# A change to a kernel

A Trainium2 kernel in raw Bass. Each change is traced through the code before it is run; then its result is given, and at the end why.

## The inputs

From the reference program:

~~~python
D_MODEL = 2048
BATCH = 1
SEQ = 256
DEPTH = 2
HEAD_DIM = 64
A_Q_HEADS = D_MODEL // (2 * HEAD_DIM)
A_KV_HEADS = 2
A_WINDOW = 128
B_HEADS = D_MODEL // (2 * HEAD_DIM)
C_HEADS = D_MODEL // HEAD_DIM
C_PAIRS = ((128, 1), (512, 4), (2048, 16))
BLOCK = 128
D_FF = ((8 * D_MODEL // 3 + 255) // 256) * 256
N_EVEN = (DEPTH + 1) // 2
N_ODD = DEPTH // 2
EVEN_IN = (A_Q_HEADS + 2 * A_KV_HEADS + 3 * B_HEADS) * HEAD_DIM
EVEN_OUT = (A_Q_HEADS + B_HEADS) * HEAD_DIM
ODD_IN = 3 * C_HEADS * HEAD_DIM
ODD_OUT = C_HEADS * HEAD_DIM
RMS_EPS = 1e-6
kernel_name = 'hybrid_swa_sink_stickbreak_dilated'
_drawn_inputs = setup_inputs
def setup_inputs(seed: int = 0) -> dict:
    key = jax.random.key(seed)
    ks = jax.random.split(key, 15)
    def normal(k, shape, scale):
        return jax.random.normal(k, shape, jnp.float32) * scale
    out_scale = (2.0 * DEPTH) ** -0.5
    return {
        'x': normal(ks[0], (BATCH, SEQ, D_MODEL), 1.0),
        'attn_norm': 1.0 + normal(ks[1], (DEPTH, D_MODEL), 0.1),
        'ffn_norm': 1.0 + normal(ks[2], (DEPTH, D_MODEL), 0.1),
        'even_w_in': normal(ks[3], (N_EVEN, D_MODEL, EVEN_IN), D_MODEL ** -0.5),
        'even_q_norm': 1.0 + normal(ks[4], (N_EVEN, HEAD_DIM), 0.1),
        'even_k_norm': 1.0 + normal(ks[5], (N_EVEN, HEAD_DIM), 0.1),
        'even_sinks': normal(ks[6], (N_EVEN, A_Q_HEADS), 0.5),
        'even_w_out': normal(ks[7], (N_EVEN, EVEN_OUT, D_MODEL), EVEN_OUT ** -0.5 * out_scale),
        'odd_w_in': normal(ks[8], (N_ODD, D_MODEL, ODD_IN), D_MODEL ** -0.5),
        'odd_q_norm': 1.0 + normal(ks[9], (N_ODD, HEAD_DIM), 0.1),
        'odd_k_norm': 1.0 + normal(ks[10], (N_ODD, HEAD_DIM), 0.1),
        'odd_w_out': normal(ks[11], (N_ODD, ODD_OUT, D_MODEL), ODD_OUT ** -0.5 * out_scale),
        'ffn_w_gate': normal(ks[12], (DEPTH, D_MODEL, D_FF), D_MODEL ** -0.5),
        'ffn_w_up': normal(ks[13], (DEPTH, D_MODEL, D_FF), D_MODEL ** -0.5),
        'ffn_w_down': normal(ks[14], (DEPTH, D_FF, D_MODEL), D_FF ** -0.5 * out_scale),
    }
def setup_inputs(seed=0):
    import zlib
    import numpy as np
    out = dict(_drawn_inputs(seed))
    spreads = {}
    factors = {'even_q_norm': 6.21,
     'even_k_norm': 5.646,
     'even_sinks': 23.683,
     'odd_q_norm': 4.162,
     'odd_k_norm': 4.096}
    for name, (base, spread) in spreads.items():
        noise = np.random.default_rng([zlib.crc32(name.encode()), seed]).standard_normal(out[name].shape)
        drawn = base * np.exp(spread * noise) if base else spread * noise
        out[name] = __import__('jax').numpy.asarray(drawn.astype(out[name].dtype))
    for name, factor in factors.items():
        out[name] = (out[name] * factor).astype(out[name].dtype)
    return out
~~~

## The kernel

This version passes the check below. Parts that the changes do not touch are left out, as marked.

~~~python
from contextlib import ExitStack, contextmanager
import numpy as np
import concourse.bass as bass
from concourse import mybir
F32 = mybir.dt.float32
F32R = mybir.dt.float32r
U16 = mybir.dt.uint16
ALU = mybir.AluOpType
ACT = mybir.ActivationFunctionType
AX_X = mybir.AxisListType.X
P = 128
HD = 64
GROUP = 8
NB = 512
CHUNK = 4 * NB
HALF = CHUNK // 2
RAW = 4
SPLIT = 4
AHEAD = 3
EPS = 1e-6
NEG = -1e30
PLAIN_Q, PLAIN_K = -1, -2
S384 = 3 * P
PAIRS = GROUP // 2
FOUR = (0, 1, 2, 3)
GROUPS_A = ((4, 7, 10, 13, 16, 19, 22, 25, 28, 31, 34, 37), (0, 1, 2, 3, None, 4, 5, 6, 7), 3)
FIRST_B = ((39, 42, 45, 48, 51, 54), FOUR, 2)
SLOTS24 = ((1, 5, 9, 13, 17, 21), FOUR, 2)
MERGE = 6
TURN_A = (8, 10, 11, 13, 16, 17, 19, 20)
TURN24 = (7, 9, 11, 13)
class Count:
    def __init__(self):
        self.c, self.per, self.i = 0, 0, None
    def past(self, n):
        return self.i is not None or self.c >= n
    def value(self, more=0, unit=1):
        at = (self.c + more) * unit
        return at if self.i is None else self.i * (self.per * unit) + at
    def slot(self, ring, more=0):
        assert self.per % ring == 0
        return (self.c + more) % ring
    def turn(self, ring, more=0, plus=0, unit=1):
        at = ((self.c + more) // ring + plus) * unit
        return at if self.i is None else self.i * (self.per // ring * unit) + at
class Counts:
    def __init__(self):
        self.half = Count()
        self.chunk = Count()
        self.x = Count()
        self.xT = Count()
        self.rms = Count()
        self.norm = Count()
        self.qkT = Count()
        self.pair = Count()
        self.hT = Count()
        self.kt = Count()
        self.sets = [Count(), Count()]
    @contextmanager
    def loop(self, eng, rounds, sets=(0, 0), **per):
        known = {"half": self.half, "chunk": self.chunk, "norm": self.norm, "qkT": self.qkT, "pair": self.pair,
                 "hT": self.hT, "kt": self.kt}
        every = [(v, per.get(k, 0)) for k, v in known.items()] + list(zip(self.sets, sets))
        start = [v.c for v, _ in every]
        with eng.Fori(0, rounds) as i:
            for v, k in every:
                v.i, v.per = (i, k) if k else (None, 0)
            yield i
            for (v, k), c in zip(every, start):
                assert v.c == c + k, (v.c, c, k)
                v.i, v.c, v.per = None, c + rounds * k, 0
def steps_at(slots, k, kind):
    at, pairs, lag = slots
    visit, later = [], []
    for i, t in enumerate(at):
        qk, mid, pv = (pairs[v] if 0 <= v < len(pairs) else None for v in (i, i - 1, i - lag))
        gone = sum(v is not None for v in pairs[:max(i - lag, 0)])
        if t == k:
            if kind == "stick":
                visit = [("mid", mid, gone), ("pv", pv, gone), ("qk", qk, gone), ("hi", pv, gone)]
            else:
                visit = [("pv", pv, gone), ("hi", pv, gone), ("qk", qk, gone)]
        if t + 1 == k:
            later += [("scale", qk, gone), ("lo", pv, gone)]
        if t + MERGE == k and kind == "soft":
            later += [("merge", qk, gone)]
    return [step for step in visit + later if step[1] is not None]
def make_constants(n_a, n_c):
    q = np.arange(P)[:, None]
    k = np.arange(P)[None, :]
    dist = np.concatenate([q - k, q + P - k, q - k], 1)
    in_a = (dist >= 0) & (dist < 128)
    count = (((dist >= 0) & (dist <= 128)).astype(int) + ((dist >= 0) & (dist % 4 == 0))
             + ((dist >= 0) & (dist % 16 == 0)))
    c_mask = np.where(count > 0, np.log(np.maximum(count, 1)), NEG)
    keep = np.concatenate([k > q, np.ones((P, P)), k > q], 1)
    parts = {
        "minus_dist": -np.maximum(dist, 0.0),
        "a_mask": np.where(in_a, 0.0, NEG),
        "b_keep": keep,
        "b_mask": np.where(keep > 0, 0.0, NEG),
        "ident": np.eye(P),
        "tri": np.where(q >= k, -1.0, 0.0),
        "ones": np.full((P, P), -1.0),
        "slopes": np.tile(np.concatenate([2.0 ** (-8.0 * np.arange(1, n_a + 1) / n_a),
                                          2.0 ** (-8.0 * np.arange(1, n_c + 1) / n_c)]), (P, 1)),
        "half": np.full((P, 16), -0.5),
    }
    return np.concatenate([v.astype(np.float32) for v in parts.values()], 1), \
        {n: v.shape[1] for n, v in parts.items()}, c_mask.astype(np.float32)
def decoder_kernel(nc, widths, x_in, attn_norm, ffn_norm, even_w_in, even_q_norm, even_k_norm, even_sinks,
                   even_w_out, odd_w_in, odd_q_norm, odd_k_norm, odd_w_out, w_gate, w_up, w_down,
                   consts, c_mask_in, out):
    _, SEQ, D = x_in.shape
    FF = w_gate.shape[2]
    MT = SEQ // P
    KT = D // P
    JB = D // NB
    FB = FF // NB
    FK = FF // P
    NA = even_sinks.shape[1]
    NC = D // HD
    CG = NC // GROUP
    assert MT == 2 and KT == 16 and JB == 4 and NA == 2 * GROUP and FF % NB == 0
    AQ, AK = NA * HD, 2 * HD
    OFF, at = {}, 0
# ... lines 127 to 129 left out
    BIG = ("minus_dist", "a_mask", "b_keep", "b_mask", "tri", "ones")
    CONSTS = len(widths) - 1 - len(BIG) + 8 + 1
    HALVES = 4 + 8 * 8 + 2 * 4 * 8 + 3 * CG * 8 + 2 * (2 * FB * 8 + FK * 2)
    BQ = AQ + 2 * AK
    with ExitStack() as ctx:
        def sb(name, shape, dt, stack=ctx):
            return stack.enter_context(nc.sbuf_tensor(name, shape, dt))
        def sem(name):
            return ctx.enter_context(nc.semaphore(name))
# ... lines 139 to 158 left out
        qT = sb("qT", [P, 4, SEQ], F32)
# ... lines 160 to 165 left out
        p_wordsT = sb("p_wordsT", [P, 2, 2, 2, S384], U16)
# ... lines 167 to 181 left out
        acc = [ctx.enter_context(nc.psum_tensor(f"acc{i}", [P, NB], F32)) for i in range(4)]
        work_all = ctx.enter_context(nc.psum_tensor("work", [P, 4, NB], F32))
        work = [work_all[:, i, :] for i in range(4)]
# ... lines 185 to 202 left out
        msq_ready = sem("msq_ready")
        rstd_ready = sem("rstd_ready")
        hsum_ready = sem("hsum_ready")
        hrstd_ready = sem("hrstd_ready")
        normed = sem("normed")
        qkT_done = sem("qkT_done")
        qkT_ready = sem("qkT_ready")
        s_done = sem("s_done")
        s_ready = sem("s_ready")
        p_made = sem("p_made")
        mid_done = sem("mid_done")
        pt_ready = sem("pt_ready")
        log_ready = sem("log_ready")
        mid_ready = sem("mid_ready")
        o_done = sem("o_done")
        ohi_ready = sem("ohi_ready")
        oT_ready = sem("oT_ready")
        words_ready = sem("words_ready")
        p_split = sem("p_split")
        p_turned = [sem(f"p_turned{i}") for i in range(2)]
        wordsT_loaded = sem("wordsT_loaded")
        hT_ready = sem("hT_ready")
        shi_ready = sem("shi_ready")
        slo_ready = sem("slo_ready")
        abs_ready = sem("abs_ready")
# ... lines 228 to 231 left out
        dist_added = sem("dist_added")
# ... lines 233 to 240 left out
        def xT_banks(j, pair):
            return (work[0:2], work[2:4], acc[0:2])[j % 2 if pair is None else pair]
        def heads_view(t):
            return t.rearrange("p m (h d) -> p (m h) d", d=HD)
        k_dup = k_nat[:, 0, :].rearrange("p (m n) -> p m n", m=MT)
        def score_banks(j, kind):
            b0 = 0 if kind == "soft" else 2 * (j % 2)
            return work_all[:, b0:b0 + 2, 0:S384]
        def out_banks(j, kind):
            b0 = 2 if kind == "soft" else 2 * (j % 2)
            return work_all[:, b0:b0 + 2, S384:NB]
        def both(t):
            return t.unsqueeze(1).broadcast_to([P, 2, S384])
        def taken_out(eng, n):
            for free, taken in zip(acc_free, n.sets):
                if taken.past(1):
                    eng.wait_ge(free, taken.value())
        def walk(eng, e):
            n = Counts()
            e.n = n
            norm_a = e.norm_a
            def half(**what):
                e.half(**what)
                n.half.c += 1
            def evacuate(dst, acc_set):
                e.evacuate(dst, acc_set)
                n.sets[acc_set].c += 1
            def xT(gain, j, needs=None, pair=None):
                e.xT(gain, j, needs, pair)
                n.xT.c += 1
            def norm_b(t):
                e.norm_b(t)
                n.norm.c += 1
            def qkT(src, dst, gain):
                e.qkT(src, dst, gain)
                n.qkT.c += 1
            def attend(slots, k, kind, kt0, layer_c=None, kv=None):
                for what, j, gone in steps_at(slots, k, kind):
                    e.attend(what, j, gone, kind, kt0, layer_c, kv)
                if k == slots[0][-1] + 1:
                    n.pair.c += sum(v is not None for v in slots[1])
            def block(acc_set, src=(xT_hi, xT_lo), extra=None, first=False, added=None):
                x0 = n.xT.c // JB * JB if n.xT.c % JB else n.xT.c - JB
                for k in range(8):
                    half(src=src, kts=(2 * k, 2 * k + 1), acc_set=acc_set, start=k == 0, stop=k == 7,
                         needs=(xT_ready, x0 + k // 2 + 1) if first else None, added=added)
                    if extra:
                        extra(k)
            def residual(banks):
                e.residual(banks)
                n.x.c += 1
            def down_residual(j, behind=0):
                e.down_residual(j, behind)
                n.x.c += 1
            def rms(step):
                if 0 <= step < JB:
                    e.squares(step)
                if step == JB:
                    e.rms()
                    n.rms.c += 1
# ... lines 301 to 326 left out
                def with_gate(k):
                    if k == 1:
                        xT(2 + layer, 3, x0)
                    rms(k - 2)
# ... lines 331 to 336 left out
                def hidden(j, k):
                    if k == 1:
                        e.hidden_words()
                    if k == 3:
                        e.hidden_turn()
                    if k == 7:
                        e.hidden(j)
                        n.hT.c += 1
                def ff_block(j, extra=None):
                    block(0, extra=lambda k: hidden(j, k))
                    e.gate(0)
                    n.sets[0].c += 1
                    block(1, extra=extra)
                    e.up(1)
                    n.sets[1].c += 1
                def stage(kt, slot):
                    e.stage(kt, slot)
                    n.kt.c += 1
# ... lines 355 to 357 left out
                def rows(at, tiles=4, start=False):
                    for t in range(tiles):
                        half(down=0, stage=t, start=start and t == 0)
                        if start:
                            hidden(FB - 1, 2 * t)
                        stage(at + t + 1, (t + 1) % 4)
                        half(down=1, stage=t, start=start and t == 0)
                        if start:
                            hidden(FB - 1, 2 * t + 1)
# ... lines 367 to 397 left out
            def with_a_queries(k):
                rms(k + 1)
                if k == 3:
                    e.evacuate_kv(1)
                    n.sets[1].c += 1
                if k == 4:
                    norm_a(k_dup)
                if k == 6:
                    norm_b(k_dup)
            block(0, extra=with_a_queries)
            evacuate(q_nat, 0)
            def layer0(t):
                if t == 0:
                    norm_a(q_nat)
                if t == 2:
                    norm_b(q_nat)
                if t == 3:
                    qkT(k_dup, kT, 1)
                    qkT(q_nat, qT, 0)
                attend(GROUPS_A, t, "soft", 0, 0, 0)
                if t == 9:
                    norm_a(q_nat)
                if t == 11:
                    norm_b(q_nat)
                if t == 16:
                    qkT(q_nat, qT, 0)
                if t == 17:
                    evacuate(q_nat, 0)
                if t == 38:
                    evacuate(v_nat, 0)
                    qkT(q_nat, qT, PLAIN_Q)
                    qkT(k_nat, kT, PLAIN_K)
                attend(FIRST_B, t, "stick", 8)
            block(1, extra=layer0)
            evacuate(q_nat, 1)
            block(0, extra=lambda k: layer0(8 + k))
            block(1, extra=lambda k: layer0(16 + k))
# ... lines 435 to 445 left out
            def with_queries(k):
                if k == 0:
                    down_residual(3, 1)
                if k == 1:
                    xT(1, 2, x0, pair=1)
                if k == 3:
                    xT(1, 3, x0 + 1, pair=0)
                rms(k - 2)
# ... lines 454 to 463 left out
                def at(t):
                    attend(SLOTS24, t, "soft", g * 4, slope0)
                    if t in (11, 19):
                        norm_a(q_nat if t == 11 else k_nat)
                    if t in (14, 22):
                        norm_b(q_nat if t == 14 else k_nat)
                    if t == 21:
                        qkT(q_nat, qT, 2)
# ... lines 472 to 482 left out
        def nothing(*args, **named):
            return None
        class Steps:
            def __init__(self, begin=nothing, first_split=nothing, half=nothing, evacuate=nothing,
                         evacuate_kv=nothing, xT=nothing, norm_a=nothing, norm_b=nothing, qkT=nothing,
                         attend=nothing, partial=nothing, residual=nothing, down_residual=nothing,
                         squares=nothing, rms=nothing, gate=nothing, up=nothing, hidden_words=nothing,
                         hidden_turn=nothing, hidden=nothing, stage=nothing):
                self.n, self.begin, self.first_split = None, begin, first_split
                self.half, self.evacuate, self.evacuate_kv, self.xT = half, evacuate, evacuate_kv, xT
                self.norm_a, self.norm_b, self.qkT, self.attend = norm_a, norm_b, qkT, attend
                self.partial, self.residual, self.down_residual = partial, residual, down_residual
                self.squares, self.rms = squares, rms
                self.gate, self.up, self.hidden, self.stage = gate, up, hidden, stage
                self.hidden_words, self.hidden_turn = hidden_words, hidden_turn
        block = ctx.enter_context(nc.Block())
        @block.sync
        def _(sp):
            n = Counts()
            def chunk(src, tiles=None):
                if n.chunk.past(RAW):
                    sp.wait_ge(lo_ready, n.chunk.value(1 - RAW, unit=2))
                s = n.chunk.slot(RAW)
                dst = raw[:, s, :]
                if tiles:
                    dst = dst.rearrange("p (t n) -> p t n", t=tiles)
                sp.dma_start(dst, src).then_inc(raw_loaded[s], 16)
                n.chunk.c += 1
            def columns(w, cols, which=range(KT // 4), turn=()):
                wv = w.rearrange("(c t p) n -> c p t n", t=4, p=P)
                for k in which:
                    chunk(wv[k][:, :, cols], 4)
                    if k in turn:
                        turn_weights()
            turned = Count()
            def turn_weights():
                turned.c += 1
                b = (turned.c - 1) % 2
                sp.wait_ge(p_split, turned.c)
                if turned.c > 2:
                    sp.wait_ge(pt_ready, turned.c - 2 + (NA // 2 if turned.c - 2 > NA // 2 else 0))
                sp.dma_start_transpose(p_wordsT[:, b, :, :, :].rearrange("p w h (k q) -> p (w h k) q", q=P),
                                       p_words[:, b, :, :, :].rearrange("p w h k -> p (w h k)")
                                       ).then_inc(p_turned[b], 16)
            def within(turns, first):
                return [t - first for t in turns if first <= t < first + 4]
            def out_projection(w, turns=()):
                for which in (range(3), [3]):
                    for j in range(JB):
                        first = 3 * j if len(which) == 3 else 12 + j
                        columns(w, slice(j * NB, (j + 1) * NB), which,
                                [k for i, k in enumerate(which) if first + i in turns])
            def feed_forward(layer):
                with n.loop(sp, FB, chunk=8) as j:
                    columns(w_gate[layer], bass.ds(j * NB, NB))
                    columns(w_up[layer], bass.ds(j * NB, NB))
                with n.loop(sp, FK // 4 - 1, chunk=4) as j:
                    for t in range(4):
                        chunk(w_down[layer][bass.ds(j * (4 * P) + t * P, P), :])
                for t in (FK - 4, FK - 3):
                    chunk(w_down[layer][t * P:(t + 1) * P, :])
                rest = w_down[layer][(FK - 2) * P:, :].rearrange("(t p) n -> p t n", p=P)
                for b in range(2):
                    chunk(rest[:, :, b * HALF:(b + 1) * HALF], 2)
            kv = even_w_in[0].rearrange("(c t p) n -> c p t n", t=8, p=P)
            for j in range(JB):
# ... lines 549 to 551 left out
                if j == 0:
                    sp.dma_start(ident[:, :], consts[:, OFF["ident"]:OFF["ident"] + P]).then_inc(gain_loaded, 16)
                if j in (0, JB - 1):
                    chunk(kv[j // 2][:, :, AQ:AQ + 2 * AK], 8)
            columns(even_w_in[0], slice(0, NB), range(2))
            for name in BIG:
                sp.dma_start(c[name][:, :], consts[:, OFF[name]:OFF[name] + widths[name]]).then_inc(big_loaded, 16)
            columns(even_w_in[0], slice(0, NB), range(2, KT // 4))
            for i, first in enumerate([NB] + [BQ + t * AQ + g * NB for g in range(2) for t in range(3)]):
                columns(even_w_in[0], slice(first, first + NB), turn=within(TURN_A, 4 * i))
            out_projection(even_w_out[0])
            feed_forward(0)
            sp.wait_ge(s_ready, 2 * PAIRS)
            sp.dma_start(c["a_mask"][:, :], c_mask_in).then_inc(mask_loaded, 16)
            for g in range(CG):
                turns = [t for t in TURN24 if t < 12 and g >= 1] + [t - 12 for t in TURN24 if t >= 12 and g >= 2]
# ... lines 568 to 571 left out
            for j in range(JB):
                for m in range(MT):
                    sp.wait_ge(result_ready, j * MT + m + 1)
                    sp.dma_start(out[0, m * P:(m + 1) * P, j * NB:(j + 1) * NB],
                                 x[:, m, j * NB:(j + 1) * NB]).then_inc(stored, 16)
            sp.wait_ge(stored, 16 * JB * MT)
        @block.gpsimd
        def _(pool):
            def begin():
                for name in widths:
                    if name not in BIG and name != "ident":
                        pool.dma_start(c[name][:, :],
                                       consts[:, OFF[name]:OFF[name] + widths[name]]).then_inc(const_loaded, 16)
                for col, g in enumerate((even_q_norm, even_k_norm, odd_q_norm, odd_k_norm)):
                    for r in range(2):
                        pool.dma_start(qk_gain[r * HD:(r + 1) * HD, col:col + 1],
                                       g.rearrange("a d -> d a")).then_inc(const_loaded, 16)
                pool.dma_start(sinks[:, :], even_sinks[0:1, :].broadcast_to([P, NA])).then_inc(const_loaded, 16)
                pool.wait_ge(const_loaded, 16 * CONSTS)
            def rms():
                pool.wait_ge(msq_ready, e.n.rms.value(1))
                pool.tensor_tensor(rstd[:, :], msq[:, :], c["half"][:, 0:MT], ALU.pow).then_inc(rstd_ready, 1)
            def norm_b(t):
                pool.wait_ge(hsum_ready, e.n.norm.value(1))
                w = GROUP if t is k_dup else MT * GROUP
                pool.tensor_tensor(hrstd[:, 0:w], hsum[:, 0:w], c["half"][:, 0:w], ALU.pow).then_inc(hrstd_ready, 1)
            e = Steps(begin=begin, rms=rms, norm_b=norm_b)
            walk(pool, e)
        @block.scalar
        def _(act):
            def split(more):
                n = e.n
                if n.half.i is None and n.half.c + more >= HALVES:
                    return
                s, r = n.half.slot(SPLIT, more), n.half.slot(2 * RAW, more)
                act.wait_ge(raw_loaded[r // 2], n.half.turn(2 * RAW, more, plus=1, unit=16))
                if n.half.i is not None or n.half.c + more >= SPLIT:
                    act.wait_ge(half_used, n.half.value(more + 1 - SPLIT))
                act.activation(w_hi[:, s, :], raw[:, r // 2, (r % 2) * HALF:(r % 2 + 1) * HALF],
                               ACT.Copy).then_inc(hi_ready, 1)
            def begin():
                for r, g in ((0, attn_norm), (2 * KT, ffn_norm)):
                    act.dma_start(s_buf[r:r + 2 * KT, 0, 0:P],
                                  g.rearrange("l (t p) -> (l t) p", p=P)).then_inc(gain_loaded, 16)
                act.preload_act_table_set("natural_log_exp_and_others")
                act.wait_ge(gainT_done, 1)
                act.activation(gains[:, :], work[3][:, 0:4 * KT], ACT.Copy).then_inc(gains_ready, 1)
                act.wait_ge(gains_ready, 1)
            def evacuate(dst, acc_set):
                n = e.n
                act.wait_ge(half_used, n.half.value())
                act.wait_ge(rstd_ready, n.rms.value())
                if dst is v_nat:
                    act.wait_ge(o_done, n.pair.value())
                elif n.qkT.past(1):
                    act.wait_ge(qkT_done, n.qkT.value())
                for m in range(MT):
                    last = act.activation(dst[:, m, :], acc[2 * acc_set + m][:, :], ACT.Copy, scale=rstd[:, m:m + 1])
                last.then_inc(acc_free[acc_set], 1)
            def evacuate_kv(acc_set):
                act.wait_ge(half_used, e.n.half.value())
                act.wait_ge(rstd_ready, 1)
                for m in range(MT):
                    for g in range(2):
                        for r in range(2):
                            act.activation(k_dup[:, m, (2 * g + r) * HD:(2 * g + r + 1) * HD],
                                           acc[2 * acc_set + m][:, g * HD:(g + 1) * HD], ACT.Copy,
                                           scale=rstd[:, m:m + 1])
                    last = act.activation(v_nat[:, m, 0:AK], acc[2 * acc_set + m][:, AK:2 * AK], ACT.Copy,
                                          scale=rstd[:, m:m + 1])
                last.then_inc(acc_free[acc_set], 1)
            def xT_high(gain, j, needs, pair):
                act.wait_ge(xT_done, e.n.xT.value(1))
                for t in range(4):
                    kt = 4 * j + t
                    last = act.activation(xT_hi[:, kt, :],
                                          xT_banks(j, pair)[t // 2][:, (t % 2) * SEQ:(t % 2 + 1) * SEQ],
                                          ACT.Copy, scale=gains[:, gain * KT + kt:gain * KT + kt + 1])
                last.then_inc(xhi_ready, 1)
            def squares(j):
# ... lines 652 to 662 left out
                last.then_inc(sumsq_ready, 1)
            def qkT(src, dst, gain):
                act.wait_ge(qkT_done, e.n.qkT.value(1))
                if e.n.qkT.c == 0 and e.n.qkT.i is None:
                    act.wait_ge(qgain_made, 1)
                banks = work[2:4] if dst is kT else work[0:2]
                if src is k_dup:
                    banks = banks[0:1]
                scale = {PLAIN_Q: HD ** -0.5, PLAIN_K: 1.0}[gain] if gain < 0 else qk_gain[:, gain:gain + 1]
                for b, bank in enumerate(banks):
                    last = act.activation(dst[:, 2 * b:2 * b + 2, :].rearrange("p a b -> p (a b)"), bank[:, :],
                                          ACT.Copy, scale=scale)
                last.then_inc(qkT_ready, 1)
            def attend(what, j, gone, kind, kt0, slope, kv):
                n = e.n
                pair = n.pair.value(j + 1)
                before = n.pair.value(j) if n.pair.past(1) or j else None
                if what == "hi":
                    act.wait_ge(o_done, pair)
                    dst = oT_hi[:, bass.ds(kt0 + j, 1), :].rearrange("p a (m q) -> p (a m) q", m=MT)
                    act.activation(dst, out_banks(j, kind), ACT.Copy).then_inc(ohi_ready, 1)
                soft = pair if kv is not None else pair - NA // 2
                if what == "merge":
                    b = (soft - 1) % 2
                    act.wait_ge(p_turned[b], 16 * ((soft + 1) // 2))
                    if before is not None:
                        act.wait_ge(o_done, before)
                    whole = t_buf[:, :, :].rearrange("p h k -> p (h k)").bitcast(U16).rearrange("p (n w) -> p n w", w=2)
                    for w in range(2):
                        last = act.activation(whole[:, :, w], p_wordsT[:, b, w, :, :].rearrange("p h k -> p (h k)"),
                                              ACT.Copy)
                    last.then_inc(pt_ready, 1)
                if (what, kind) == ("mid", "stick"):
                    act.wait_ge(s_ready, pair)
                    act.activation(p_buf[:, :, :], p_buf[:, :, :], ACT.Exp).then_inc(pt_ready, 1)
                if (what, kind) == ("qk", "soft"):
                    act.wait_ge(s_ready, pair)
                    if soft > 1:
                        act.wait_ge(p_split, soft - 1)
                    for b in range(2):
                        for m, (lo, hi) in enumerate(((0, P), (P, S384))):
                            last = act.activation(p_buf[:, b, lo:hi], s_buf[:, b, lo:hi], ACT.Exp,
                                                  bias=nmax[:, b, m:m + 1], accum_out=den[:, b, m:m + 1])
                        if kv is not None:
                            at = slope + 2 * j + b
                            last = act.activation(sink_e[:, b, :], nmax[:, b, :], ACT.Exp, bias=sinks[:, at:at + 1])
                    last.then_inc(p_made, 1)
                if (what, kind) == ("qk", "stick"):
                    act.wait_ge(s_done, pair)
                    act.wait_ge(mid_ready, before)
                    k = pair - NA // 2
                    act.activation(s_buf[:, :, :], score_banks(j, kind), ACT.Abs).then_inc(abs_ready, 1)
# ... lines 715 to 718 left out
            def gate(acc_set):
                n = e.n
                act.wait_ge(half_used, n.half.value())
                act.wait_ge(rstd_ready, n.rms.value())
                if n.sets[1].past(1):
                    act.wait_ge(acc_free[1], n.sets[1].value())
                for m in range(MT):
                    last = act.activation(silu_g[:, m, :], acc[2 * acc_set + m][:, :], ACT.Silu,
                                          scale=rstd[:, m:m + 1])
                last.then_inc(acc_free[acc_set], 1)
            def hidden_turn():
                n = e.n
                act.wait_ge(words_ready, n.hT.value(1))
                act.nop(nofuse=True)
                for w in range(2):
                    for m in range(MT):
                        act.dma_start_transpose(wordsT[:, w, :, m * P:(m + 1) * P],
                                                words[:, w, m, :]).then_inc(wordsT_loaded, 16)
            def stage(kt, t):
                n = e.n
                act.wait_ge(hT_ready, n.hT.value())
                if n.kt.past(4):
                    act.wait_ge(half_used, n.half.value(-4))
                act.activation(stage_hi[:, t, :], hT[:, bass.ds(kt, 1), :].rearrange("p a b -> p (a b)"),
                               ACT.Copy).then_inc(shi_ready, 1)
            e = Steps(begin=begin, first_split=split, half=lambda **w: split(AHEAD), evacuate=evacuate,
                      evacuate_kv=evacuate_kv, xT=xT_high, squares=squares, qkT=qkT, attend=attend,
# ... lines 746 to 748 left out
        def _(dve):
            def split(more):
                n = e.n
                if n.half.i is None and n.half.c + more >= HALVES:
                    return
                s, r = n.half.slot(SPLIT, more), n.half.slot(2 * RAW, more)
                dve.wait_ge(hi_ready, n.half.value(more + 1))
                dve.tensor_tensor(w_lo[:, s, :], raw[:, r // 2, (r % 2) * HALF:(r % 2 + 1) * HALF],
                                  w_hi[:, s, :].bitcast(F32), ALU.subtract).then_inc(lo_ready, 1)
            def first_split(k):
                if k < AHEAD - 1:
                    split(k)
            def evacuate_kv(acc_set):
                dve.wait_ge(const_loaded, 16 * CONSTS)
                for col in (0, 2):
                    last = dve.tensor_scalar(qk_gain[:, col:col + 1], qk_gain[:, col:col + 1], HD ** -0.5, None,
                                             ALU.mult)
                last.then_inc(qgain_made, 1)
            def xT_low(gain, j, needs, pair):
                dve.wait_ge(xhi_ready, e.n.xT.value(1))
                for t in range(4):
                    kt = 4 * j + t
                    last = dve.scalar_tensor_tensor(
                        out=xT_lo[:, kt, :], in0=xT_banks(j, pair)[t // 2][:, (t % 2) * SEQ:(t % 2 + 1) * SEQ],
                        scalar=gains[:, gain * KT + kt:gain * KT + kt + 1], in1=xT_hi[:, kt, :].bitcast(F32),
                        op0=ALU.mult, op1=ALU.subtract)
                last.then_inc(xT_ready, 1)
            def rms():
                k = e.n.rms.value(1)
                dve.wait_ge(sumsq_ready, k * JB)
                dve.tensor_reduce(msq[:, :], sumsq[:, :, :], AX_X, ALU.add).then_inc(sum_made, 1)
                dve.wait_ge(sum_made, k)
                dve.tensor_scalar(msq[:, :], msq[:, :], 1.0 / D, EPS, ALU.mult, ALU.add).then_inc(msq_ready, 1)
            def norm_a(t):
                k = e.n.norm.value(1)
                v = heads_view(t)
                w = v.shape[1]
                sqv = sq[:, :, :].rearrange("p m n -> p (m n)")[:, 0:w * HD].rearrange("p (h d) -> p h d", d=HD)
                taken_out(dve, e.n)
                dve.tensor_tensor(sqv, v, v, ALU.mult).then_inc(sq_made, 1)
                dve.wait_ge(sq_made, k)
                dve.tensor_reduce(hsum[:, 0:w], sqv, AX_X, ALU.add).then_inc(hsum_made, 1)
                dve.wait_ge(hsum_made, k)
                dve.tensor_scalar(hsum[:, 0:w], hsum[:, 0:w], 1.0 / HD, EPS, ALU.mult, ALU.add).then_inc(hsum_ready, 1)
            def norm_b(t):
                v = heads_view(t)
                w = v.shape[1]
                dve.wait_ge(hrstd_ready, e.n.norm.value(1))
                dve.tensor_tensor(v, v, hrstd[:, 0:w].unsqueeze(2).broadcast_to([P, w, HD]),
                                  ALU.mult).then_inc(normed, 1)
            def attend(what, j, gone, kind, kt0, slope, kv):
                n = e.n
                pair = n.pair.value(j + 1)
# ... lines 802 to 809 left out
                if (what, kind) == ("mid", "stick"):
                    dve.wait_ge(mid_done, pair - NA // 2)
                    dve.wait_ge(o_done, n.pair.value(j))
                    dve.tensor_tensor(p_buf[:, :, :], score_banks(j, kind), both(c["b_mask"][:, :]),
                                      ALU.add).then_inc(s_ready, 1)
                if (what, kind) == ("qk", "soft"):
# ... lines 816 to 818 left out
                    for b in range(2):
                        at = bass.ds(slope + 2 * j + b, 1)
                        last = dve.scalar_tensor_tensor(out=s_buf[:, b, :], in0=c["minus_dist"][:, :],
                                                        scalar=c["slopes"][:, at], in1=work[b][:, 0:S384],
                                                        op0=ALU.mult, op1=ALU.add)
                    last.then_inc(dist_added, 1)
                    if kv is None:
                        dve.wait_ge(mask_loaded, 16)
                    dve.wait_ge(dist_added, soft)
                    dve.nop(nofuse=True)
                    for b in range(2):
# ... lines 830 to 833 left out
                    last.then_inc(max_made, 1)
                    dve.wait_ge(max_made, soft)
                    if kv is None:
                        last = dve.tensor_scalar(nmax[:, :, :], smax[:, :, :], -1.0, None, ALU.mult)
# ... lines 838 to 843 left out
                if (what, kind) == ("scale", "soft"):
                    dve.wait_ge(p_made, soft)
                    if kv is not None:
                        dve.tensor_tensor(den[:, :, :], den[:, :, :], sink_e[:, :, :], ALU.add).then_inc(den_made, 1)
                        dve.wait_ge(den_made, pair)
                    dve.reciprocal(rden[:, :, :], den[:, :, :]).then_inc(rden_made, 1)
                    dve.wait_ge(rden_made, soft)
                    for b in range(2):
                        for m, (lo, hi) in enumerate(((0, P), (P, S384))):
# ... lines 853 to 857 left out
                    if soft > 2:
                        dve.wait_ge(p_turned[at], 16 * ((soft - 1) // 2))
                    parts = p_buf[:, :, :].rearrange("p h k -> p (h k)").bitcast(U16).rearrange("p (n w) -> p n w", w=2)
                    for w in range(2):
# ... lines 862 to 873 left out
            def partial(banks, j):
                n = e.n
                dve.wait_ge(half_used, n.half.value())
                dve.wait_ge(sumsq_ready, n.rms.value(unit=JB))
                for m in range(MT):
                    xs = x[:, m, j * NB:(j + 1) * NB]
                    last = dve.tensor_tensor(xs, banks[m][:, :], xs, ALU.add)
                last.then_inc(acc_free[j % 2], 1)
            def residual(banks):
                n = e.n
                j = n.x.c % JB
                dve.wait_ge(half_used, n.half.value())
                for s in range(2):
                    dve.wait_ge(acc_free[s], n.sets[s].value())
                for m in range(MT):
                    xs = x[:, m, j * NB:(j + 1) * NB]
                    last = dve.tensor_tensor(xs, banks[m][:, :], xs, ALU.add)
                last.then_inc(x_ready, 1)
# ... lines 892 to 908 left out
            def up(acc_set):
                n = e.n
                dve.wait_ge(half_used, n.half.value())
                dve.wait_ge(acc_free[0], n.sets[0].value())
                if n.hT.past(1):
                    dve.wait_ge(words_ready, n.hT.value())
                for m in range(MT):
                    last = dve.scalar_tensor_tensor(out=hid[:, m, :], in0=acc[2 * acc_set + m][:, :],
                                                    scalar=rstd[:, m:m + 1], in1=silu_g[:, m, :],
                                                    op0=ALU.mult, op1=ALU.mult)
                last.then_inc(acc_free[acc_set], 1)
            def hidden_words():
                n = e.n
                dve.wait_ge(acc_free[1], n.sets[1].value())
                if n.hT.past(1):
                    dve.wait_ge(wordsT_loaded, n.hT.value(unit=4 * 16))
                pairs = hid[:, :, :].rearrange("p m n -> p (m n)").bitcast(U16).rearrange("p (n w) -> p n w", w=2)
                for w in range(2):
                    last = dve.tensor_copy(words[:, w, :, :].rearrange("p m n -> p (m n)"), pairs[:, :, w])
                last.then_inc(words_ready, 1)
            def hidden(j):
                n = e.n
                dve.wait_ge(wordsT_loaded, n.hT.value(1, unit=4 * 16))
                pairs = hT[:, bass.ds(j * 4, 4), :].rearrange("p a q -> p (a q)").bitcast(U16)
                for w in range(2):
                    last = dve.tensor_copy(pairs.rearrange("p (n w) -> p n w", w=2)[:, :, w],
                                           wordsT[:, w, :, :].rearrange("p a q -> p (a q)"))
                last.then_inc(hT_ready, 1)
            def stage(kt, t):
                dve.wait_ge(shi_ready, e.n.kt.value(1))
                dve.tensor_tensor(stage_lo[:, t, :], hT[:, bass.ds(kt, 1), :].rearrange("p a b -> p (a b)"),
                                  stage_hi[:, t, :].bitcast(F32), ALU.subtract).then_inc(slo_ready, 1)
            e = Steps(first_split=first_split, half=lambda **w: split(AHEAD - 1), evacuate_kv=evacuate_kv, xT=xT_low,
                      rms=rms, norm_a=norm_a, norm_b=norm_b, attend=attend, partial=partial,
                      residual=residual, down_residual=down_residual, up=up, hidden_words=hidden_words,
                      hidden=hidden, stage=stage)
            walk(dve, e)
        @block.tensor
        def _(pe):
            def begin():
                pe.wait_ge(gain_loaded, 16 * 3)
                pe.transpose(work[3][:, 0:4 * KT], s_buf[0:4 * KT, 0, 0:P],
                             ident[0:4 * KT, 0:4 * KT]).then_inc(gainT_done, 1)
            def three(out_ps, x_hi, x_lo, wh, wl, start, stop):
                pe.matmul(out_ps, x_hi, wh, start=start, stop=False)
                pe.matmul(out_ps, x_hi, wl, start=False, stop=False)
                return pe.matmul(out_ps, x_lo, wh, start=False, stop=stop)
            def half(src=None, kts=None, acc_set=None, start=False, stop=False, width=NB, needs=None,
                     added=None, down=None, stage=None, staged_since=0):
                n = e.n
                s = n.half.slot(SPLIT)
                pe.wait_ge(lo_ready, n.half.value(1))
                if down is None:
                    if start and n.sets[acc_set].past(1):
                        pe.wait_ge(acc_free[acc_set], n.sets[acc_set].value())
                    if start and added is not None:
# ... lines 965 to 987 left out
            def four_by_two(src, banks, tiles=4):
                for t in range(tiles):
                    for m in range(MT):
                        at = (t % 2) * SEQ + m * P
                        last = pe.transpose(banks[t // 2][:, at:at + P], src(m, t), ident[:, :])
                return last
            def xT(gain, j, needs, pair):
                n = e.n
                if needs is None:
                    pe.wait_ge(x_loaded[j], 32)
                else:
                    pe.wait_ge(x_ready, needs)
                if n.xT.c >= 2:
                    pe.wait_ge(xT_ready, n.xT.c - 1)
                if n.xT.c == 1:
                    pe.wait_ge(gains_ready, 1)
                four_by_two(lambda m, t: x[:, m, (4 * j + t) * P:(4 * j + t + 1) * P],
                            xT_banks(j, pair)).then_inc(xT_done, 1)
            def qkT(src, dst, gain):
                n = e.n
                if gain < 0:
                    taken_out(pe, n)
                else:
                    pe.wait_ge(normed, n.norm.value())
                if dst is kT and n.pair.past(1):
                    pe.wait_ge(oT_ready, n.pair.value())
                banks = work[2:4] if dst is kT else work[0:2]
                four_by_two(lambda m, t: src[:, m, t * P:(t + 1) * P], banks,
                            2 if src is k_dup else 4).then_inc(qkT_done, 1)
            def attend(what, j, gone, kind, kt0, slope, kv):
                n = e.n
                pair = n.pair.value(j + 1)
                rows = [slice(b * HD, (b + 1) * HD) for b in range(2)]
                if what == "pv":
                    pe.wait_ge(pt_ready, pair)
                    if n.pair.past(1) or j:
                        pe.wait_ge(oT_ready, n.pair.value(j))
                    pt, o = t_buf if kind == "soft" else p_buf, out_banks(j, kind)
                    for k, m, first, stop in ((0, 1, True, False), (0, 0, True, True), (1, 1, False, True)):
                        for b in range(2):
                            h = 2 * (j % 4) + b if kv is None else j // 4
                            last = pe.matmul(o[rows[b], m, :], v_nat[:, k, h * HD:(h + 1) * HD],
                                             pt[:, b, (k + m) * P:(k + m + 1) * P], start=first, stop=stop)
                    last.then_inc(o_done, 1)
                if (what, kind) == ("mid", "stick"):
                    pe.wait_ge(mid_ready, pair)
                    pe.wait_ge(oT_ready, n.pair.value(gone))
                    banks = score_banks(j, kind)
                    for b in range(2):
                        pe.matmul(banks[:, b, :], c["tri"][:, :], t_buf[:, b, :], start=False, stop=False,
                                  skip_group_check=True)
                        last = pe.matmul(banks[:, b, P:SEQ], c["ones"][:, :], t_buf[:, b, SEQ:S384], start=False,
                                         stop=True, skip_group_check=True)
                    last.then_inc(mid_done, 1)
                if what == "qk" and j % PAIRS == 0:
                    pe.wait_ge(qkT_ready, n.qkT.value())
                    taken_out(pe, n)
                if (what, kind) == ("qk", "soft"):
                    soft = pair if kv is not None else pair - NA // 2
                    if soft > 1:
                        pe.wait_ge(dist_added, soft - 1)
                    key = j if kv is None else j // 4
                    for m, (lo, hi) in ((1, (P, S384)), (0, (0, P))):
                        for b in range(2):
                            last = pe.matmul(work[b][:, lo:hi], qT[rows[b], j % 4, m * P:(m + 1) * P],
                                             kT[rows[b], key, 0:hi - lo], start=True, stop=True)
                    last.then_inc(s_done, 1)
                if (what, kind) == ("qk", "stick"):
                    banks = score_banks(j, kind)
                    for b in range(2):
                        pe.matmul(banks[:, b, 0:SEQ], kT[rows[b], j, 0:P], qT[rows[b], j, :], start=True, stop=False,
                                  skip_group_check=True)
                    for b in range(2):
                        last = pe.matmul(banks[:, b, SEQ:S384], kT[rows[b], j, P:SEQ], qT[rows[b], j, P:SEQ],
                                         start=False, stop=False, skip_group_check=True)
                    last.then_inc(s_done, 1)
            e = Steps(begin=begin, half=half, xT=xT, qkT=qkT, attend=attend)
            walk(pe, e)
_INS = ['x', 'attn_norm', 'ffn_norm', 'even_w_in', 'even_q_norm', 'even_k_norm', 'even_sinks', 'even_w_out',
        'odd_w_in', 'odd_q_norm', 'odd_k_norm', 'odd_w_out', 'ffn_w_gate', 'ffn_w_up', 'ffn_w_down']
def kernel(**inputs):
# ... lines 1069 to 1075 left out
    for name, a in [(name, inputs[name]) for name in _INS] + [('consts', consts), ('c_mask', c_mask)]:
        a = _np.ascontiguousarray(a)
        arrays[f"in_{name}_dram"] = a
        args.append(nc.dram_tensor(f"in_{name}_dram", a.shape, _mybir.dt.from_np(a.dtype), kind="ExternalInput").ap())
    args.append(nc.dram_tensor("out_0_dram", inputs['x'].shape, _mybir.dt.float32, kind="ExternalOutput").ap())
# ... lines 1081 to 1084 left out
~~~

## The check

Each version is built for the chip and then run in the instruction-level simulator with its race detector on. The run must end, and the outputs must be finite and agree with the reference within bounds. A version can fail by a data race, a semaphore race, a deadlock, NaN or inf, wrong values, a read of memory that it has not written, or a refusal by the build. The simulator fills memory that was never written with NaN and refuses most reads of bytes that still belong to an earlier tile.

## Change 1, to the kernel above

~~~diff
--- before.py
+++ after.py
@@ -23,12 +23,11 @@
 S384 = 3 * P
 PAIRS = GROUP // 2
 FOUR = (0, 1, 2, 3)
-GROUPS_A = ((4, 7, 10, 13, 16, 19, 22, 25, 28, 31, 34, 37), (0, 1, 2, 3, None, 4, 5, 6, 7), 3)
-FIRST_B = ((39, 42, 45, 48, 51, 54), FOUR, 2)
-SLOTS24 = ((1, 5, 9, 13, 17, 21), FOUR, 2)
-MERGE = 6
-TURN_A = (8, 10, 11, 13, 16, 17, 19, 20)
-TURN24 = (7, 9, 11, 13)
+GROUPS_A = ((4, 7, 11, 14, 17, 21, 24, 27, 31, 34, 37), (0, 1, 2, 3, 4, 5, 6, 7), 3, 7)
+FIRST_B = ((39, 42, 45, 48, 51, 54), FOUR, 2, 0)
+SLOTS24 = ((1, 5, 9, 13, 17, 21), FOUR, 2, 6)
+TURN_A = (7, 9, 11, 12, 14, 16, 17, 19)
+TURN24 = (5, 7, 9, 11)
 class Count:
     def __init__(self):
         self.c, self.per, self.i = 0, 0, None
@@ -70,7 +69,7 @@
                 assert v.c == c + k, (v.c, c, k)
                 v.i, v.c, v.per = None, c + rounds * k, 0
 def steps_at(slots, k, kind):
-    at, pairs, lag = slots
+    at, pairs, lag, merge = slots
     visit, later = [], []
     for i, t in enumerate(at):
         qk, mid, pv = (pairs[v] if 0 <= v < len(pairs) else None for v in (i, i - 1, i - lag))
@@ -82,8 +81,9 @@
                 visit = [("pv", pv, gone), ("hi", pv, gone), ("qk", qk, gone)]
         if t + 1 == k:
             later += [("scale", qk, gone), ("lo", pv, gone)]
-        if t + MERGE == k and kind == "soft":
-            later += [("merge", qk, gone)]
+        for w in range(2):
+            if t + merge + w == k and kind == "soft":
+                later += [(("merge low", "merge high")[w], qk, gone)]
     return [step for step in visit + later if step[1] is not None]
 def make_constants(n_a, n_c):
     q = np.arange(P)[:, None]
@@ -212,6 +212,7 @@
         p_made = sem("p_made")
         mid_done = sem("mid_done")
         pt_ready = sem("pt_ready")
+        pt_merged = sem("pt_merged")
         log_ready = sem("log_ready")
         mid_ready = sem("mid_ready")
         o_done = sem("o_done")
@@ -419,7 +420,7 @@
                     norm_a(q_nat)
                 if t == 11:
                     norm_b(q_nat)
-                if t == 16:
+                if t == 15:
                     qkT(q_nat, qT, 0)
                 if t == 17:
                     evacuate(q_nat, 0)
@@ -520,7 +521,7 @@
                 b = (turned.c - 1) % 2
                 sp.wait_ge(p_split, turned.c)
                 if turned.c > 2:
-                    sp.wait_ge(pt_ready, turned.c - 2 + (NA // 2 if turned.c - 2 > NA // 2 else 0))
+                    sp.wait_ge(pt_merged, 2 * (turned.c - 2))
                 sp.dma_start_transpose(p_wordsT[:, b, :, :, :].rearrange("p w h (k q) -> p (w h k) q", q=P),
                                        p_words[:, b, :, :, :].rearrange("p w h k -> p (w h k)")
                                        ).then_inc(p_turned[b], 16)
@@ -682,16 +683,15 @@
                     dst = oT_hi[:, bass.ds(kt0 + j, 1), :].rearrange("p a (m q) -> p (a m) q", m=MT)
                     act.activation(dst, out_banks(j, kind), ACT.Copy).then_inc(ohi_ready, 1)
                 soft = pair if kv is not None else pair - NA // 2
-                if what == "merge":
-                    b = (soft - 1) % 2
-                    act.wait_ge(p_turned[b], 16 * ((soft + 1) // 2))
-                    if before is not None:
-                        act.wait_ge(o_done, before)
+                if what in ("merge low", "merge high"):
+                    b, w = (soft - 1) % 2, int(what == "merge high")
+                    if w == 0:
+                        act.wait_ge(p_turned[b], 16 * ((soft + 1) // 2))
+                        if before is not None:
+                            act.wait_ge(o_done, before)
                     whole = t_buf[:, :, :].rearrange("p h k -> p (h k)").bitcast(U16).rearrange("p (n w) -> p n w", w=2)
-                    for w in range(2):
-                        last = act.activation(whole[:, :, w], p_wordsT[:, b, w, :, :].rearrange("p h k -> p (h k)"),
-                                              ACT.Copy)
-                    last.then_inc(pt_ready, 1)
+                    act.activation(whole[:, :, w], p_wordsT[:, b, w, :, :].rearrange("p h k -> p (h k)"),
+                                   ACT.Copy).then_inc(pt_merged, 1)
                 if (what, kind) == ("mid", "stick"):
                     act.wait_ge(s_ready, pair)
                     act.activation(p_buf[:, :, :], p_buf[:, :, :], ACT.Exp).then_inc(pt_ready, 1)
@@ -945,6 +945,7 @@
             walk(dve, e)
         @block.tensor
         def _(pe):
+            scored = Count()
             def begin():
                 pe.wait_ge(gain_loaded, 16 * 3)
                 pe.transpose(work[3][:, 0:4 * KT], s_buf[0:4 * KT, 0, 0:P],
@@ -1011,6 +1012,8 @@
                     pe.wait_ge(normed, n.norm.value())
                 if dst is kT and n.pair.past(1):
                     pe.wait_ge(oT_ready, n.pair.value())
+                if dst is qT and scored.c:
+                    pe.wait_ge(dist_added, scored.c)
                 banks = work[2:4] if dst is kT else work[0:2]
                 four_by_two(lambda m, t: src[:, m, t * P:(t + 1) * P], banks,
                             2 if src is k_dup else 4).then_inc(qkT_done, 1)
@@ -1019,7 +1022,10 @@
                 pair = n.pair.value(j + 1)
                 rows = [slice(b * HD, (b + 1) * HD) for b in range(2)]
                 if what == "pv":
-                    pe.wait_ge(pt_ready, pair)
+                    if kind == "soft":
+                        pe.wait_ge(pt_merged, 2 * (pair if kv is not None else pair - NA // 2))
+                    else:
+                        pe.wait_ge(pt_ready, pair - NA // 2)
                     if n.pair.past(1) or j:
                         pe.wait_ge(oT_ready, n.pair.value(j))
                     pt, o = t_buf if kind == "soft" else p_buf, out_banks(j, kind)
@@ -1046,6 +1052,7 @@
                     soft = pair if kv is not None else pair - NA // 2
                     if soft > 1:
                         pe.wait_ge(dist_added, soft - 1)
+                    scored.c = soft
                     key = j if kv is None else j // 4
                     for m, (lo, hi) in ((1, (P, S384)), (0, (0, P))):
                         for b in range(2):
~~~

### Trace

1. The hunks in order.
 - Constants: `GROUPS_A` loses its `None`, and its slots become 4,7,11,14,17,21,24,27,31,34,37 with lag 3 and merge 7. `FIRST_B` gets 0 and `SLOTS24` gets 6. `TURN_A` and `TURN24` move the transposes on SP.
 - `steps_at`: unpacks four fields, and emits "merge low" at t+merge and "merge high" one later.
 - New semaphore `pt_merged`.
 - `layer0`: the second `qkT(q_nat, qT, 0)` moves from t=16 to 15 (work[0:2], qT).
 - SP: the guard on `p_wordsT` becomes `pt_merged >= 2 * (turned.c - 2)`.
 - ScalarE merge: one word half per call into t_buf, each incrementing `pt_merged`.
 - PE: `scored`; qkT to qT waits `dist_added`; pv waits `pt_merged` (soft) or `pt_ready, pair - NA // 2` (stick); qk stores `scored.c`.

2. Schedule of the A heads, worked out from `steps_at`.
 - qk j=0..7 at 4,7,11,14,17,21,24,27.
 - scale at 5,8,12,15,18,22,25,28.
 - merge low at 11,14,18,21,24,28,31,34.
 - merge high at 12,15,19,22,25,29,32,35.
 - pv (i-3) at 14,17,21,24,27,31,34,37.
 Each high lands before its pv. At k=14 ScalarE runs hi(0), qk(3), then low(1), which waits `o_done` 1. PE issues that pv(0) in the same step, and it waits only `pt_merged` 2 from k=12. The same holds at 21, 24, 31 and 34, where pv also waits `oT_ready`, raised by the lo of an earlier step. No cycle here.

3. Schedule of SLOTS24: qk 1,5,9,13; scale 2,6,10,14; low 7,11,15,19; high 8,12,16,20; pv 9,13,17,21. Every high precedes its pv by one step. low(1) at 11 needs pv(0) from 9.

4. Is t_buf overwritten while pv reads it? Low waits `act.wait_ge(o_done, before)`. High has no wait but follows low on the ScalarE queue, and nothing issues another pv that reads t_buf between them: pv(j) needs `2 * soft` increments. For pair 0 the `before is not None` test skips the wait, and t_buf has no earlier pv. The first soft pair of layer 1 has before = 16, so the last stick pv is done, and PE mids precede it in order. Closed.

5. Are both word halves complete before pv? Soft 1 waits 2, soft 8 waits 16, and layer 1's first pair has pair 17, soft 9, wait 18. ScalarE alone increments, twice per pair: 16 after A, then 17 and 18. Stick adds none. The value is exact and has a single source, so no other increment can meet it.

6. Stick pv. `pt_ready` is now raised only by the stick exp, 1 to 8 for pairs 9 to 16. The wait `pair - NA // 2` gives 1 to 8, since NA // 2 = 8. Every printed user of `pt_ready` has been updated. Hidden parts of attend cannot be checked.

7. p_wordsT reuse. Turn 3 waits `pt_merged` 2, which is high(0), the last read of buffer 0. Turn 10 waits 16 and turn 11 waits 18, high of soft 9. The old stick offset correctly disappears. p_words reuse keeps `p_turned[at], 16 * ((soft - 1) // 2)`. A second transpose into one `p_turned[b]` waits `p_split`, which follows that wait, so two DMAs never fill one count together.

8. Can SP hang by sitting in a turn while weights are needed? Chunk c holds halves 2c and 2c+1. Issuing it needs lo of chunk c-4. DVE at step t makes lo of half t+2, and ScalarE makes hi of half t+3.
 - Turn 1 after chunk 7: lo through 7 (DVE step 5), `p_split` 1 (DVE 5). Low(0) at ScalarE 11 needs half 14, chunk 7, already issued.
 - Turn 2 after chunk 9: lo 11 (DVE 9), split at 8; low(1) at 14 needs half 17, chunk 8.
 - Turn 3 after 11: DVE 13, high(0) at 12; needed at 18.
 - Turn 4 after 12: lo 17 and split at DVE 15, high(1) at 15; needed at 21.
 - Turn 5 after 14: DVE 19, high(2) at 19; needed at 24.
 - Turn 6 after 16: DVE 23, high(3) at 22; needed at 28.
 - Turn 7 after 17: DVE 25, high(4) at 25; needed at 31.
 - Turn 8 after 19: DVE 29, high(5) at 29; needed at 34.
 DVE's own waits on turns are met too: scale(2) at 12 needs turn 1, scale(4) at 18 needs turn 3, scale(7) at 28 needs turn 6. All earlier, no cycle.

9. Layer 1 with turns 5,7,9,11. Taking the group's 12 chunks against 24 steps:
 - Turn 1 after chunk 5 needs lo 3 and the split at DVE 2; low at ScalarE 7 needs half 10, chunk 5.
 - Turn 2 after 7: split at 6; low at 11 needs half 14, chunk 7.
 - Turn 3 after 9: split at 10, high(0) at 8; low at 15 needs half 18, chunk 9.
 - Turn 4 after 11: split at 14, high(1) at 12; low at 19 needs half 22, chunk 11.
 Tight but each chunk is issued before its turn. The `t - 12` list becomes empty, as 11 < 12. The call for the last group is in lines left out (568 to 571). Whether it derives its turns from `TURN24` is not visible.

10. qkT at t=15 writes work[0:2]. Who last read them? DVE's score add for qk(3), issued at 14. PE now waits `dist_added` with scored.c = 4, raised by DVE at 14 after all reads of work[b]. qk(3) matmuls themselves read qT earlier on PE; the Trainium skill's TensorE page says matmuls complete in program order, so ScalarE's write of qT after `qkT_done` is behind them. qk(4) at 17 has j % 4 == 0 and waits `qkT_ready`, so work[0:2] are emptied and qT is new. norm_b at 11 precedes, and `normed` is waited. Closed.

11. qk(4) now precedes `evacuate(q_nat, 0)` at t=17. `taken_out` then waits set counts [1, 2], both met by evacuations before step 8. The evacuation waits `qkT_done` 3, so q_nat is no longer read. No inversion.

12. Closer spacing of qk. ScalarE exp of soft n waits `p_split` n-1, whose scale always precedes (12 before 14, 15 before 17). DVE overwrites s_buf and nmax only after scale(j-1), which waited `p_made`. work[0:2] waits `dist_added, soft - 1`. All hold with no `None` gap.

13. End of group A: last slot is still 37, so n.pair becomes 8 at k=38, before v_nat is evacuated with `o_done` 8. qT's PLAIN transposition waits `dist_added` 8. FIRST_B's times are unchanged. `scored.c` is a plain integer here, since soft already indexes in Python.

14. Operands: the merge uses the same shapes, strides and SBUF buffers as before, one word at a time. One more semaphore; no new memory.

15. Weighing: no fault found in printed lines. The riskiest new access is the transposition into work[0:2] at t=15, closed by `pe.wait_ge(dist_added, scored.c)`. Next is t_buf's half merges, closed by the `o_done` wait and the doubled count. Remaining doubt is in the hidden turns of the last projection and any hidden use of `pt_ready` or three-field slots. Forecast: it passes.

Verdict before the run: it passes the check (chance of passing: 86 in 100).

### Result

The version passed the check. It also gave the right result on a Trainium2 chip.

## Why change 1 passed

A near version failed with a data race:

~~~text
PsumBankConflict: PSUM bank conflict (core 0): DVE READ(work) and the earlier PE WRITE(work) both use PSUM bank 4, partitions 0-31, and nothing orders them: the earlier instruction is PE instruction #455 and engine DVE is only synchronized with PE instructions through #439.
Prior Instruction I-5510 :  PE Matmult out=[dt.float32@work_set+384:[[2048, 128], [1, 128]]] in=[dt.float32@ident_set:[[128, 128], [1, 128]], dt.float32@q_nat_set+640:[[1024, 128], [1, 128]]] start_tensor_calc=True stop_tensor_calc=True is_transpose=True tile_size=(128, 128) tile_position=(0, 0) 
[cut]
~~~

From that version to this one:

~~~diff
--- before.py
+++ after.py
@@ -946,4 +946,5 @@
         @block.tensor
         def _(pe):
+            scored = Count()
             def begin():
                 pe.wait_ge(gain_loaded, 16 * 3)
@@ -1012,4 +1013,6 @@
                 if dst is kT and n.pair.past(1):
                     pe.wait_ge(oT_ready, n.pair.value())
+                if dst is qT and scored.c:
+                    pe.wait_ge(dist_added, scored.c)
                 banks = work[2:4] if dst is kT else work[0:2]
                 four_by_two(lambda m, t: src[:, m, t * P:(t + 1) * P], banks,
@@ -1050,4 +1053,5 @@
                     if soft > 1:
                         pe.wait_ge(dist_added, soft - 1)
+                    scored.c = soft
                     key = j if kv is None else j // 4
                     for m, (lo, hi) in ((1, (P, S384)), (0, (0, P))):
~~~

The tightest place is the moved `if t == 15:` call of `qkT(q_nat, qT, 0)`. PE transposes into `work[0:2]` one step after qk(3) put its scores there at slot 14, and DVE still has to read `in1=work[b][:, 0:S384]`. In the kernel before the change, PE at 16 first waited in pv(1) for `pt_ready` 2. ScalarE raised that at 13, after its exp of pair 4 had waited `s_ready` 4, which orders the DVE read before the transposes. In the new timing PE's last such wait is pv(0) at 14, on `pt_merged` 2 from ScalarE step 12, and the lo half that step 15 needs comes from DVE step 13. Neither covers DVE's step 14.

`pe.wait_ge(dist_added, scored.c)` with `scored.c` = 4 closes it. The near version lacks exactly this. Its message names a transpose of `q_nat_set+640` into `work_set+384`, which is t=1, m=1 of `four_by_two` in bank 4, against a DVE read of `work`. The read is likely the score add of pair 4: #455 is 16 after #439, matching 12 matmuls of a half plus four transposes, though the body of `half` is partly left out. The rule comes from the message and the Trainium skill's PSUM page: two engines on one bank and quadrant need an ordering.

The trace in hindsight. The forecast was right. Step 10 decided it: it asked who last read `work[0:2]`, found DVE at 14, and closed it with `dist_added` at 4. The near version's run confirms that this wait is needed. The trace did not show that the older waits no longer reach that read. Recounting gives the same slots, turns, halves and semaphore values in steps 2 to 9. Step 12 leans partly on left-out lines 816 to 818, and step 9 left the last group's turns in lines 568 to 571 open. The pass settles that doubt, and the one about unseen users of `pt_ready` or three-field slots, for the simulator; the chip run gave the right result too.

To carry over. When a PE write into a shared PSUM bank is moved to an earlier step, recount which wait on PE still follows the other engine's last read of that bank, since the old order may have come only through an unrelated semaphore such as `pt_ready`.
